# A change to a kernel

A Trainium2 kernel in Tile for eight cores. Each change is traced through the code before it is run; then its result is given, and at the end why.

## The inputs

From the reference program:

~~~python
D_MODEL = 1024
BATCH = 1
SEQ = 1024
DEPTH = 1
GRID_W = 64
HEAD_DIM = 64
N_HEADS_DIL = 8
N_HEADS_NA = 8
WIDTH_DIL = N_HEADS_DIL * HEAD_DIM
WIDTH_NA = N_HEADS_NA * HEAD_DIM
DIL_PATTERNS = ((128, 1), (512, 4), (2048, 16))
QUERY_BLOCK = 64
NA_ROWS_MAX = 8
NA_COLS = 16
T5_BUCKETS = 32
T5_MAX_DISTANCE = 1024
D_FF = 2816
CONV_WIDTH = 3
RMS_EPS = 1e-6
IN_SPLITS = (WIDTH_DIL, WIDTH_DIL, WIDTH_DIL, WIDTH_NA, WIDTH_NA, WIDTH_NA, D_MODEL, D_MODEL)
IN_COLS = sum(IN_SPLITS)
kernel_name = "hybrid_dilated_neighbourhood_gated_encoder"
_drawn_inputs = setup_float32
def setup_float32(seed: int = 0) -> dict:
    key = jax.random.key(0)
    ks = jax.random.split(key, 20)
    f32 = jnp.float32
    nrm = lambda k, shape, s: (jax.random.normal(k, shape, f32) * s)
    return {
        "x": nrm(ks[0], (BATCH, SEQ, D_MODEL), 1.0),
        "c": nrm(ks[1], (BATCH, D_MODEL), 1.0),
        "w_ada": nrm(ks[2], (DEPTH, D_MODEL, 6 * D_MODEL), D_MODEL ** -0.5),
        "b_ada": nrm(ks[3], (DEPTH, 6 * D_MODEL), 0.02),
        "g_mix": 1.0 + nrm(ks[4], (DEPTH, D_MODEL), 0.02),
        "w_in": nrm(ks[5], (DEPTH, D_MODEL, IN_COLS), D_MODEL ** -0.5),
        "rel_bias": nrm(ks[6], (T5_BUCKETS, N_HEADS_DIL), 0.5),
        "na_rpb": nrm(ks[7], (DEPTH, N_HEADS_NA, 2 * NA_ROWS_MAX - 1, 2 * NA_COLS - 1), 0.5),
        "w_branch_dil": nrm(ks[8], (DEPTH, WIDTH_DIL, D_MODEL), WIDTH_DIL ** -0.5),
        "w_branch_na": nrm(ks[9], (DEPTH, WIDTH_NA, D_MODEL), WIDTH_NA ** -0.5),
        "w_out": nrm(ks[10], (DEPTH, D_MODEL, D_MODEL), D_MODEL ** -0.5),
        "g_ffn": 1.0 + nrm(ks[11], (DEPTH, D_MODEL), 0.02),
        "w_up": nrm(ks[12], (DEPTH, D_MODEL, 2 * D_FF), D_MODEL ** -0.5),
        "conv_w": nrm(ks[13], (DEPTH, CONV_WIDTH, 2 * D_FF), CONV_WIDTH ** -0.5),
        "conv_b": nrm(ks[14], (DEPTH, 2 * D_FF), 0.01),
        "w_down": nrm(ks[15], (DEPTH, D_FF, D_MODEL), D_FF ** -0.5),
        "g_final": 1.0 + nrm(ks[16], (D_MODEL,), 0.02),
    }
def setup_float32(seed=0):
    import zlib
    import numpy as np
    out = dict(_drawn_inputs(seed))
    spreads = {}
    factors = {'g_mix': 8.0, 'g_ffn': 4.053, 'conv_b': 21.502, 'g_final': 8.289}
    for name, (base, spread) in spreads.items():
        noise = np.random.default_rng([zlib.crc32(name.encode()), seed]).standard_normal(out[name].shape)
        drawn = base * np.exp(spread * noise) if base else spread * noise
        out[name] = __import__('jax').numpy.asarray(drawn.astype(out[name].dtype))
    for name, factor in factors.items():
        out[name] = (out[name] * factor).astype(out[name].dtype)
    return out
def setup_inputs():
    return {k: jnp.asarray(v).astype(jnp.bfloat16) for k, v in setup_float32(0).items()}
~~~

## The kernel

This version passes the check below. Parts that the changes do not touch are left out, as marked.

~~~python
import math
import numpy as np
import concourse.bass as bass
import concourse.tile as tile
from concourse import mybir
from concourse.libnrt import PhysicalAddress, get_dma_mask_from_physical, logical_to_physical_core_id
DT = mybir.dt
BF = DT.bfloat16
F32 = DT.float32
F32R = DT.float32r
ALU = mybir.AluOpType
AF = mybir.ActivationFunctionType
AX = mybir.AxisListType
ET = mybir.EngineType
# ... lines 15 to 37 left out
def _consts():
# ... lines 39 to 56 left out
    out["identb"] = ident.astype(b)
    out["flip"] = np.ascontiguousarray(ident[::-1]).astype(b)
# ... lines 59 to 70 left out
    for qg in range(2):
        row = 8 * qg + qr
        start = np.clip(row - 4, 0, 8)
        kr = np.arange(12) + (0 if qg == 0 else 4)
        rm[:, qg] = np.where((kr[None] >= start[:, None]) & (kr[None] < start[:, None] + 8), 0.0, NEG)
    cm = np.zeros((128, 3, 32), np.float32)
    for i, (q0, k0) in enumerate(((0, 0), (16, 8), (48, 32))):
        col = q0 + qc
        start = np.clip(col - 8, 0, 48)
        kc = k0 + np.arange(32)
# ... lines 81 to 87 left out
    res["cbf"] = np.concatenate(
        [out["identb"], out["flip"], out["namask"], out["selT"].reshape(128, 512)], 1
# ... lines 90 to 94 left out
def kernel(tc, ins, outs):
    nc = tc.nc
    V, A, G, P, S = nc.vector, nc.scalar, nc.gpsimd, nc.tensor, nc.sync
# ... lines 98 to 109 left out
    pid_a = A.partition_id()
    par_a = A.snap(pid_a % 2)
    par_g = G.snap(G.partition_id() % 2)
    es = ExitStack()
    with es:
        W = es.enter_context(tc.sbuf_pool(name="W", bufs=1))
        D = es.enter_context(tc.tile_pool(name="D", bufs=1, space=bass.MemoryType.DRAM))
        PS = es.enter_context(tc.psum_pool(name="PS", bufs=1))
        def psA(shape, dtype, name):
            return PS.tile(shape, dtype, name=name, tag="A", bufs=5)
        def psB(shape, dtype, name):
            return PS.tile(shape, dtype, name=name, tag="A", bufs=5)
        def psG(shape, dtype, name):
            return PS.tile(shape, dtype, name=name, tag="G", bufs=1)
        def psO(shape, dtype, name):
            return PS.tile(shape, dtype, name=name, tag="O", bufs=2)
# ... lines 126 to 135 left out
        A.activation(warm[:, 0:1], epst[0:1, :], AF.Tanh)
        def inv_rms(dst, parts, n):
            V.tensor_reduce(parts[:, n : n + 1], parts[:, 0:n], axis=AX.X, op=ALU.add)
            A.activation(dst[:], parts[:, n : n + 1], AF.Sqrt, scale=1.0 / 1024, bias=epst[:])
            V.reciprocal(dst[:], dst[:])
# ... lines 141 to 149 left out
        phA = tc.alloc_tile_pool(name="phA", bufs=1)
        vec = W.tile([24, 128], BF, name="vec")
        A.dma_start(out=vec[0:8, :], in_=ins["c"][0].rearrange("(k p) -> k p", p=128))
        cbf = W.tile([128, 888], BF, name="cbf")
        A.dma_start(out=cbf[:], in_=C["cbf"][:, :])
        identb, flipb, namask = cbf[:, 0:128], cbf[:, 128:256], cbf[:, 256:376]
        selT = cbf[:, 376:888].rearrange("p (r q) -> p r q", r=4)
        wa1 = W.tile([128, 8, 256], BF, name="wa1", tag="wa")
        for k in range(0, 8, 4):
            S.dma_start(
                out=wa1[:, k : k + 4, :],
                in_=w_ada[128 * k : 128 * k + 512, bass.ds(pid_s * 256, 256)].rearrange("(k p) c -> p k c", p=128),
            )
        badar = phA.tile([1, 768], BF, name="badar")
        S.dma_start(out=badar[:, 0:256], in_=ins["b_ada"][:, bass.ds(pid_s * 256, 256)])
# ... lines 165 to 179 left out
        G.memset(relb[32:34, :], 1.0)
        rp0 = W.tile([24, 64], BF, name="rp0")
        G.memset(rp0[:], 0.0)
        G.dma_start(out=rp0[4:19, 16:47], in_=ins["na_rpb"][0, 0])
        G.dma_start(out=relb[0:32, :], in_=ins["rel_bias"][:, :])
        onehot = phA.tile([34, N1 + N2], BF, name="onehot", tag="tb")
        G.dma_start(out=onehot[:], in_=C["onehot"][:, :])
        rscr = D.tile([24, 64], BF, name="rscr")
        G.dma_start(out=rscr[:], in_=rp0[:])
# ... lines 189 to 193 left out
        ones1 = W.tile([1, 2], BF, name="ones1")
        V.memset(ones1[:, 0:1], 1.0)
        V.memset(ones1[:, 1:2], 0.0)
        onesf = W.tile([128, 128], F32, name="onesf")
        V.memset(onesf[:], 1.0)
        def colvec(i, name):
            pv_ = psB([128, 8 * i], BF, "pv" + name)
            P.transpose(pv_[:], vec[0 : 8 * i, :], identb[0 : 8 * i, 0 : 8 * i])
            cv_ = W.tile([128, 8 * i], F32, name="cv" + name)
            V.tensor_copy(cv_[:], pv_[:])
            return cv_
        colc = colvec(1, "c")
        th = W.tile([128, 8], F32, name="th")
        A.activation(th[:], colc[:], AF.Tanh, scale=0.5)
        thc = W.tile([128, 8], F32, name="thc")
        V.scalar_tensor_tensor(thc[:], th[:], 1.0, colc[:], op0=ALU.add, op1=ALU.mult)
# ... lines 210 to 230 stand in the diff
                d = r ^ k
                send(c1, n1, arm, r, d, ada1[:, 2 * r : 2 * r + 2], ada1s[:], c1.sems[0], c1.sems[3])
        c1.wait_inc(c1.sems[0], 96, acquire=[ada1[:]], expected_ns=2000)
        V.tensor_copy(xt[0:1, 3, 0:1], ada1s[0:1, 0:1])
        colg = colvec(3, "g")
        S.dma_start(out=xt[:, 3, :], in_=x_d[384:512, :])
        S.dma_start(out=cf32[:, 0:128], in_=C["cf32"][:, 0:128])
        load_wq((2, 3, 4, 5))
        for t in range(4, 8):
            S.dma_start(out=xt[:, t, :], in_=x_d[128 * t : 128 * t + 128, :])
        S.dma_start(out=cf32[:, 128:644], in_=C["cf32"][:, 128:644])
        S.dma_start(out=xown[:], in_=x_d[bass.ds(pid_s * 128, 128), :])
        S.dma_start(out=badar[:, 256:768], in_=ins["b_ada"][:, bass.ds(pid_s * 512 + 2048, 512)])
# ... lines 244 to 253 left out
                in_=ins["conv_b"][0, bass.ds(off, 1408)].rearrange("(f p) -> f p", p=128),
            )
        hmk = W.tile([128, 2], F32, name="hmk")
        S.dma_start(out=hmk[:], in_=C["halomask"][bass.ds(pid_s, 1), :].to_broadcast([128, 2]))
        G.dma_start(
            out=Zf[:], in_=_ap(rscr[:], 0, [[64, 8], [1, 16], [1, 1024]]),
        )
        brow = phA.tile([1, N1 + N2], BF, name="brow", tag="ta")
        for i, (a0, n) in enumerate(((0, N1), (N1, N2))):
            pb = psB([1, n], F32, f"pbr{i}")
            P.matmul(pb[:], lhsT=relb[:], rhs=onehot[:, a0 : a0 + n], start=True, stop=True)
# ... lines 265 to 271 stand in the diff
        )
        xT = W.tile([128, 8, 1024], F32R, name="xT", tag="big2")
        ss = W.tile([128, 9], F32, name="ss")
        rstd = W.tile([128, 9], F32, name="rstd")
        P1 = phA.tile([128, 8, 256], BF, name="P1")
        rstdb = phA.tile([128, 1024], F32, name="rstdb", tag="t4")
        def square_sum(src, col, on_act):
            if on_act:
                A.activation(P1[:, 0:4, :].rearrange("p a b -> p (a b)"), src, AF.Square, accum_out=ss[:, col : col + 1])
            else:
                V.tensor_tensor_reduce(
                    P1[:, 4:8, :].rearrange("p a b -> p (a b)"), src, src, scale=1.0, scalar=0.0, op0=ALU.mult, op1=ALU.add,
                    accum_out=ss[:, col : col + 1],
                )
        def stats(lo, hi, name):
            A.activation(ss[:, lo:hi], ss[:, lo:hi], AF.Sqrt, scale=1.0 / 1024, bias=epst[:])
            V.reciprocal(rstd[:, lo:hi], ss[:, lo:hi])
        def transpose_x(h):
            for kp in range(4):
                pt = psA([128, 2, 512], BF, f"ptx{h}_{kp}")
                for kk in range(2):
                    k = 2 * kp + kk
                    for q in range(4):
                        P.transpose(
                            pt[:, kk, 128 * q : 128 * q + 128], xt[:, 4 * h + q, 128 * k : 128 * k + 128], identb
                        )
                dst = xT[:, 2 * kp : 2 * kp + 2, 512 * h : 512 * h + 512]
                if kp % 2 == 0:
                    A.copy(dst, pt[:])
                else:
                    V.tensor_copy(dst, pt[:])
# ... lines 303 to 309 left out
        def spread_rstd(h):
            pr = psB([128, 512], F32, f"pr{h}")
            for q in range(4):
                P.matmul(
                    pr[:, 128 * q : 128 * q + 128],
                    lhsT=rstd[:, 4 * h + q : 4 * h + q + 1].to_broadcast([128, 128]), rhs=identf, start=True, stop=True,
                )
            A.copy(rstdb[:, 512 * h : 512 * h + 512], pr[:])
        V.tensor_copy(P1[0:1, 0, 0:1], siluc[0:1, 0, 0:1])
        A.activation(warm[:, 2:3], siluc[0:1, 0, 0:1], AF.Sqrt, scale=0.0)
# ... lines 320 to 322 left out
        V.scalar_tensor_tensor(aco[:], ada1[:, 8:16], 1.0, colg[:, 8:16], op0=ALU.add, op1=ALU.mult)
        wqr = W.tile([128, 8, 384], F32R, name="wqr", tag="bwA")
        def fold(ct, e):
            for kh in range(2):
                ks, cs_ = slice(4 * kh, 4 * kh + 4), slice(128 * ct, 128 * ct + 128)
                e.tensor_tensor(
                    wqr[:, ks, cs_], wqb[:, ks, cs_], aco[:, ks].unsqueeze(2).to_broadcast([128, 4, 128]), op=ALU.mult
                )
        fold(0, V)
        fold(1, G)
# ... lines 333 to 337 left out
        qT = phA.tile([128, 1024], F32R, name="qT")
        kT = phA.tile([128, 1024], F32R, name="kT")
        vT = phA.tile([128, 1024], BF, name="vT")
        bq = W.tile([128, 3], F32, name="bq")
        def qkv(h, ct):
            sl = slice(512 * h, 512 * h + 512)
            pq = psB([128, 512], F32, f"pq{h}{ct}")
            for k in range(8):
                P.matmul(
                    pq[:], lhsT=wqr[:, k, 128 * ct : 128 * ct + 128], rhs=xT[:, k, sl],
                    start=(k == 0), stop=(k == 7),
                )
            if h == 0 and ct == 0:
                spread_rstd(0)
                pbq = psO([128, 3, 2], F32, "pbq")
                for c_ in range(3):
                    for k in range(8):
                        P.matmul(
                            pbq[:, c_, :], lhsT=wqb[:, k, 128 * c_ : 128 * c_ + 128], rhs=bhl[:, k, :],
                            start=(k == 0), stop=(k == 7), skip_group_check=True,
# ... lines 358 to 363 stand in the diff
                A.activation(qT[0:64, sl], tq[0:64, :], AF.Identity, scale=0.125, bias=bq[0:64, 0:1])
                A.activation(
                    qT[64:128, sl].rearrange("d (b r c) -> d r b c", b=4, c=16),
                    tq[64:128, :].rearrange("d (r b c) -> d r b c", b=4, c=16), AF.Identity, scale=0.125,
                    bias=bq[64:128, 0:1],
                )
            else:
                A.activation((kT if ct == 1 else vT)[:, sl], tq[:], AF.Identity, bias=bq[:, ct : ct + 1])
        qkv(0, 0)
        qkv(0, 1)
        token_squares(1)
        transpose_x(1)
        token_stats(1)
# ... lines 377 to 383 stand in the diff
            (Zf[:, 0:512], 512, Z[:, 0:8, :].rearrange("p a b -> p (a b)")),
            (Zf[:, 512:1024], 512, Z[:, 8:16, :].rearrange("p a b -> p (a b)")),
        )
        def flip_bias(i):
            src, n, dst = flips[i]
            pfl = psB([128, n], F32, f"pfl{i}")
            P.matmul(pfl[:], lhsT=flipb, rhs=src, start=True, stop=True)
            A.copy(dst, pfl[:])
        xho = phA.tile([128, 1024], BF, name="xho", tag="xh")
        V.tensor_scalar(xho[:], xown[:], rstd[:, 8:9], None, op0=ALU.mult)
        pxo = psB([128, 8, 128], BF, "pxo")
        for k in range(8):
            P.transpose(pxo[:, k, :], xho[:, 128 * k : 128 * k + 128], identb)
        hown = phA.tile([128, 8, 128], BF, name="hown")
        for k in range(8):
            V.tensor_scalar(
                hown[:, k, :], pxo[:, k, :], aco[:, k : k + 1], ada1[:, k : k + 1], op0=ALU.mult, op1=ALU.add
            )
        flip_bias(0)
        qkv(1, 0)
        qkv(1, 1)
        for i in range(1, 4):
            flip_bias(i)
        nab = phA.tile([128, 2, 3, 12, 32], BF, name="nab")
        for qg in range(2):
            e0 = 4 if qg == 0 else 0
            eng = G
            for ci, sh in enumerate((0, -8, -16)):
                dst = nab[:, qg, ci, :, :]
                eng.tensor_tensor(
                    dst, Z[:, e0 : e0 + 12, 16 + sh : 48 + sh],
                    namask[:, 12 * qg : 12 * qg + 12].unsqueeze(2).to_broadcast([128, 12, 32]), op=ALU.add,
                )
                eng.tensor_tensor(
                    dst, dst,
                    namask[:, 24 + 32 * ci : 56 + 32 * ci].unsqueeze(1).to_broadcast([128, 12, 32]), op=ALU.add,
# ... lines 420 to 427 left out
        wa2 = W.tile([128, 8, 512], BF, name="wa2", tag="wa")
        S.dma_start(
            out=wa2[:], in_=w_ada[:, bass.ds(pid_s * 512 + 2048, 512)].rearrange("(k p) c -> p k c", p=128)
# ... lines 431 to 438 left out
        for i, nm_ in enumerate(("w_branch_dil", "w_branch_na")):
# ... lines 440 to 442 left out
                    in_=ins[nm_][0, 128 * k : 128 * k + 256, :].rearrange("(k p) c -> p k c", p=128),
                )
        tg = W.tile([128, 16, 128], BF, name="tg")
        gate_ps = {}
        def gate_step(c):
            q, j = c // 4, c % 4
            if j == 0:
                gate_ps[q] = psG([128, 4, 128], F32, f"pg{q}")
            pg = gate_ps[q]
            for k in range(8):
                P.matmul(
# ... lines 454 to 461 stand in the diff
        cv = W.tile([128, 88], F32, name="cv")
        V.tensor_copy(cv[:], pcv[:])
        Vd = phA.tile([128, 19, 64], BF, name="Vd", tag="tc")
        Vn = phA.tile([128, 16, 64], BF, name="Vn", tag="tb")
        starts = [0, 128] + [64 + 128 * i for i in range(7)] + [768, 896]
        vN = phA.tile([128, 4, 16, 32], BF, name="vN", tag="t4")
        def v_dil():
            pvd = psB([128, 16, 64], BF, "pvd")
            for i, k0 in enumerate(starts):
                P.transpose(pvd[:, i, :], vT[0:64, k0 : k0 + 128], identb[0:64, 0:64])
            V.tensor_copy(Vd[:, 0:11, :], pvd[:, 0:11, :])
            pvc = psB([128, 16, 64], BF, "pvc")
            for i in range(8):
                r, kb = i // 2, i % 2
                P.transpose(
                    pvc[:, i, :], vT[0:64, :].rearrange("d (l r) -> d r l", r=4)[:, r, 128 * kb : 128 * kb + 128],
                    identb[0:64, 0:64],
                )
            V.tensor_copy(Vd[:, 11:19, :], pvc[:, 0:8, :])
        def v_na():
            for cb, c0 in enumerate((0, 8, 24, 32)):
                G.tensor_copy(
                    vN[64:128, cb, :, :], vT[64:128, :].rearrange("d (r c) -> d r c", c=64)[:, :, c0 : c0 + 32]
                )
        def v_na2():
            pvn = psB([128, 16, 64], BF, "pvn")
            for i in range(16):
                g_, cb = i // 4, i % 4
                P.transpose(
                    pvn[:, i, :], vN[64:128, cb, 4 * g_ : 4 * g_ + 4, :].rearrange("d r c -> d (r c)"),
                    identb[64:128, 64:128],
                )
            V.tensor_copy(Vn[:], pvn[:])
        nm = W.tile([128, 24], F32, name="nm")
        ll = W.tile([128, 24], F32, name="ll")
        P2 = phA.tile([128, 8, 256], BF, name="P2")
        Pn = phA.tile([128, 8, 384], BF, name="Pn", tag="td")
        def softmax_piece(ps_ap, bias_ap, dst, col, n):
            sb = phA.tile([128, n], F32, name=f"sb{col}", tag="sb", bufs=4)
            V.tensor_tensor_reduce(
                sb[:], ps_ap, bias_ap, scale=-1.0, scalar=3.0e38, op0=ALU.add, op1=ALU.min,
                accum_out=nm[:, col : col + 1],
            )
            A.activation(
# ... lines 506 to 691 stand in the diff
            for k in range(8):
                d = r ^ k
                for br in range(2):
                    send(
# ... lines 696 to 703 stand in the diff
        a2 = W.tile([128, 8], F32, name="a2")
        V.scalar_tensor_tensor(a2[:], ada2[:, 16:24], 1.0, colg[:, 16:24], op0=ALU.add, op1=ALU.mult)
        par_ = psB([32, 128], F32, "par_")
        P.transpose(par_[:], ada2[:], identf)
        arow = W.tile([32, 128], BF, name="arow")
        V.tensor_copy(arow[:], par_[:])
        gscr = D.tile([32, 128], BF, name="gscr")
        G.dma_start(out=gscr[:], in_=arow[:])
        phA.release()
        cc_stack.close()
        ph3 = tc.alloc_tile_pool(name="ph3", bufs=1)
# ... lines 715 to 723 left out
        for i in range(2):
            G.dma_start(out=gb[:, i, :], in_=_ap(gscr[:], 24 * 128 * i, [[0, 128], [1, 1024]]))
        wup = W.tile([128, 8, 2, 1408], BF, name="wup", tag="big2")
        def load_up(f0, f1, gate):
            cs_ = slice(128 * f0, 128 * f1)
            V.tensor_copy(wup[0:1, 0, 0, 128 * f0 : 128 * f0 + 1], gate)
            for k in range(0, 8, 4):
                for hf in range(2):
                    S.dma_start(
                        out=wup[:, k : k + 4, hf, cs_],
                        in_=w_up[
                            128 * k : 128 * k + 512, bass.ds(par_s * 1408 + (2816 * hf + 128 * f0), 128 * (f1 - f0))
# ... lines 736 to 740 left out
        G.dma_start(out=gfb[:], in_=_ap(ins["g_final"][:], 0, [[0, 128], [1, 1024]]))
        mg = ph3.tile([128, 8, 128], BF, name="mg")
        for q in range(2):
            py = []
            for br in range(2):
                pp = psA([128, 4, 128], F32, f"py{q}{br}")
                for j in range(4):
                    c = 4 * q + j
                    for k in range(4):
                        P.matmul(
                            pp[:, j, :], lhsT=wb[:, 4 * br + k, 128 * c : 128 * c + 128], rhs=oall[:, 4 * br + k, :],
                            start=(k == 0), stop=(k == 3), skip_group_check=True,
                        )
                py.append(pp)
            ma = ph3.tile([128, 512], BF, name=f"ma{q}", tag="ma")
            mb = ph3.tile([128, 512], BF, name=f"mb{q}", tag="mb")
            for br, mm in ((0, ma), (1, mb)):
                V.scalar_tensor_tensor(
                    mm[:], tg[:, 8 * br + 4 * q : 8 * br + 4 * q + 4, :].rearrange("p a b -> p (a b)"), 1.0,
                    py[br][:].rearrange("p a b -> p (a b)"), op0=ALU.add, op1=ALU.mult,
                )
            V.tensor_tensor(mg[:, 4 * q : 4 * q + 4, :].rearrange("p a b -> p (a b)"), ma[:], mb[:], op=ALU.add)
        A.activation(warm[:, 1:2], mg[0:1, 0, 0:1], AF.Sqrt, scale=0.0)
# ... lines 764 to 766 left out
        for q in range(2):
            sl = slice(512 * q, 512 * q + 512)
            pw = psB([128, 512], F32, f"pw{q}")
            for k in range(8):
                P.matmul(pw[:], lhsT=mg[:, k, :], rhs=wo[:, k, sl], start=(k == 0), stop=(k == 7))
            for i, (c0, c1_) in enumerate(((0, 512),) if q == 0 else ((0, 256), (256, 512))):
                sp, n_ = slice(512 * q + c0, 512 * q + c1_), c1_ - c0
                V.scalar_tensor_tensor(x2[:, sp], pw[:, c0:c1_], 0.5, gb[:, 0, sp], op0=ALU.mult, op1=ALU.mult)
                V.tensor_tensor(x2[:, sp], x2[:, sp], xown[:, sp], op=ALU.add)
                jk = ph3.tile([128, 512], BF, name=f"jq{q}{i}", tag="jk")
                A.activation(jk[:, 0:n_], x2[:, sp], AF.Square, accum_out=s2[:, q + i : q + i + 1])
                G.tensor_copy(x2b[:, sp], x2[:, sp])
# ... lines 779 to 781 left out
        V.tensor_scalar(dg2[:], identb, r2[:], None, op0=ALU.mult)
        h2own = ph3.tile([128, 8, 130], BF, name="h2own")
        for e_ in (0, 129):
            G.memset(h2own[:, :, e_ : e_ + 1], 0.0)
        for q in range(2):
            ph = psA([128, 4, 128], F32, f"ph{q}")
            for j in range(4):
                c = 4 * q + j
                P.matmul(ph[:, j, :], lhsT=x2b[:, 128 * c : 128 * c + 128], rhs=dg2[:], start=True, stop=True)
            for j in range(4):
                c = 4 * q + j
                if c % 2 == 0:
                    A.activation(
                        h2own[:, c, 1:129], ph[:, j, :], AF.Identity,
                        bias=ada2[:, 8 + c : 9 + c], scale=a2[:, c : c + 1],
                    )
                else:
                    V.tensor_scalar(
                        h2own[:, c, 1:129], ph[:, j, :], a2[:, c : c + 1],
                        ada2[:, 8 + c : 9 + c], op0=ALU.mult, op1=ALU.add,
                    )
        A.activation(warm[:, 2:3], r2[0:1, :], AF.Gelu_apprx_tanh)
        hs = ph3.tile([128, 2, 8], BF, name="hs")
        for i, tk in enumerate((1, 128)):
            V.tensor_scalar(
                hs[:, i, :], h2own[:, :, tk], hmk[:, i : i + 1], None, op0=ALU.mult
            )
        for arm in tc.SwitchCoreId([ET.Pool], n=128):
# ... lines 810 to 814 left out
        V.tensor_copy(h2all[:, bass.ds(par_v, 1), :, :], h2own[:].unsqueeze(1))
# ... lines 816 to 835 left out
        for f in range(11):
            res = []
            for hf in range(2):
                pu = (psA if hf == 0 else psB)([128, 2, 130], F32, f"pu{f}{hf}")
                for k in range(8):
                    P.matmul(
# ... lines 842 to 844 left out
                y = ph3.tile([128, 2, 128], F32, name=f"y{f}{hf}", tag="y", bufs=4)
                ci = 44 * hf + f
                A.activation(
                    y[:], pu[:, :, 1:129], AF.Identity, scale=cv[:, ci + 11 : ci + 12], bias=cv[:, ci + 33 : ci + 34]
                )
                V.scalar_tensor_tensor(y[:], pu[:, :, 0:128], cv[:, ci : ci + 1], y[:], op0=ALU.mult, op1=ALU.add)
                V.scalar_tensor_tensor(y[:], pu[:, :, 2:130], cv[:, ci + 22 : ci + 23], y[:], op0=ALU.mult, op1=ALU.add)
                res.append(y)
            ge = ph3.tile([128, 2, 128], F32, name=f"ge{f}", tag="ge", bufs=2)
            A.activation(ge[:], res[1][:], AF.Gelu_apprx_tanh)
            V.tensor_tensor(
                act[:, :, f, :], ge[:], res[0][:], op=ALU.mult,
            )
            G.tensor_copy(aown[:, f, :].unsqueeze(1), act[:, bass.ds(par_g, 1), f, :])
        for arm in tc.SwitchCoreId([ET.Pool], n=128):
# ... lines 860 to 864 left out
        pd = [psO([128, 512], F32, f"pd{q}") for q in range(2)]
        for half in range(2):
            for q in range(2):
                for kt in range(11 * half, 11 * half + 11):
                    lhs = aown[:, kt, :] if kt < 11 else apeer[:, kt - 11, :]
                    P.matmul(
                        pd[q][:], lhsT=lhs, rhs=wdn[:, kt, 512 * q : 512 * q + 512], start=(kt == 0), stop=(kt == 21),
                        skip_group_check=True,
                    )
        A.activation(warm[:, 3:4], act[0:1, 0, 10, 0:1], AF.Sqrt, scale=0.0)
        x3g = ph3.tile([128, 1024], F32, name="x3g")
        pieces = ((0, 512), (512, 768), (768, 1024))
        for i, (c0, c1_) in enumerate(pieces):
            sl = slice(c0, c1_)
            V.tensor_tensor(x3[:, sl], pd[c0 // 512][:, c0 % 512 : c0 % 512 + c1_ - c0], gb[:, 1, sl], op=ALU.mult)
# ... lines 880 to 888 left out
        for arm in tc.SwitchCoreId([ET.Pool, ET.SP], n=128):
            r = arm.logical % 8
            for q in range(2):
                sl = slice(512 * q, 512 * q + 512)
                if r != 0:
                    send(c2, n2, arm, r, 0, fin[:, r - 1, sl], fo[:, sl], c2.sems[3 + q], c2.sems[5])
                else:
                    c2.wait_inc(c2.sems[3 + q], 80, acquire=[fin[:, :, sl]], expected_ns=2000)
# ... lines 897 to 900 left out
~~~

## The check

Each version is built for the chip and then run in the instruction-level simulator with its race detector on. The run must end, and the outputs must be finite and agree with the reference within bounds. A version can fail by a data race, a semaphore race, a deadlock, NaN or inf, wrong values, a read of memory that it has not written, or a refusal by the build. The simulator fills memory that was never written with NaN and refuses most reads of bytes that still belong to an earlier tile. Tile gives a tile its slot at its first write; tiles of one tag take their slots in the order in which the code first writes them, while other ready work may be reordered; a deadlock over slots is found when the kernel is built.

## Change 1, to the kernel above

~~~diff
--- before.py
+++ after.py
@@ -210,21 +210,23 @@
         siluc = W.tile([128, 8, 2], BF, name="siluc")
         V.tensor_scalar(siluc[:, :, 0], thc[:], 0.5, None, op0=ALU.mult)
         V.scalar_tensor_tensor(siluc[:, :, 1], thc[:], 0.5, siluc[:, :, 0], op0=ALU.mult, op1=ALU.subtract)
-        def ada_part(wt, nb, b0, dst, name):
-            pa_ = psB([128, nb, 2], F32, name)
-            for i in range(nb):
-                for k in range(8):
-                    P.matmul(
-                        pa_[:, i, :], lhsT=wt[:, k, 128 * i : 128 * i + 128], rhs=siluc[:, k, :],
-                        start=(k == 0), stop=False, skip_group_check=True,
-                    )
+        def ada_columns(pa_, wt, i, b0):
+            for k in range(8):
                 P.matmul(
-                    pa_[:, i, :], lhsT=badar[0:1, b0 + 128 * i : b0 + 128 * i + 128], rhs=ones1[:],
-                    start=False, stop=True, skip_group_check=True,
-                )
+                    pa_[:, i, :], lhsT=wt[:, k, 128 * i : 128 * i + 128], rhs=siluc[:, k, :],
+                    start=(k == 0), stop=False, skip_group_check=True,
+                )
+            P.matmul(
+                pa_[:, i, :], lhsT=badar[0:1, b0 + 128 * i : b0 + 128 * i + 128], rhs=ones1[:],
+                start=False, stop=True, skip_group_check=True,
+            )
+        def ada_sum(pa_, dst):
             V.tensor_reduce(dst[:], pa_[:], axis=AX.X, op=ALU.add)
         ada1s = W.tile([128, 2], F32, name="ada1s")
-        ada_part(wa1, 2, 0, ada1s, "pa1")
+        pa1 = psB([128, 2, 2], F32, "pa1")
+        for i in range(2):
+            ada_columns(pa1, wa1, i, 0)
+        ada_sum(pa1, ada1s)
         for arm in tc.SwitchCoreId([ET.Pool], n=128):
             r = arm.logical % 8
             for k in range(8):
@@ -265,7 +267,7 @@
             A.copy(brow[:, a0 : a0 + n], pb[:])
         scr = D.tile([1, N1 + N2], BF, name="scr")
         G.dma_start(out=scr[:], in_=brow[:])
-        skew = phA.tile([128, 896], BF, name="skew")
+        skew = phA.tile([128, 896], BF, name="skew", tag="sk")
         G.dma_start(out=skew[:, 0:384], in_=_ap(scr[:], 0, [[1, 128], [1, 384]]))
         G.dma_start(
             out=skew[:, 384:896].rearrange("p (b u) -> p b u", b=2), in_=_ap(scr[:], N1 + 128, [[1, 128], [-128, 2], [1, 256]])
@@ -358,6 +360,11 @@
                         )
                 V.tensor_reduce(bq[:], pbq[:], axis=AX.X, op=ALU.add)
                 V.tensor_scalar(bq[:, 0:1], bq[:, 0:1], 0.125, None, op0=ALU.mult)
+            if ct == 2:
+                return pq
+            qkv_evac(h, ct, pq)
+        def qkv_evac(h, ct, pq):
+            sl = slice(512 * h, 512 * h + 512)
             tq = phA.tile([128, 512], F32, name=f"tq{h}{ct}", tag="sb", bufs=4)
             V.tensor_tensor(tq[:], pq[:], rstdb[:, sl], op=ALU.mult)
             if ct == 0:
@@ -377,7 +384,7 @@
         spread_rstd(1)
         b1 = phA.tile([128, 384], BF, name="b1")
         b2 = phA.tile([128, 2, 256], BF, name="b2")
-        Z = phA.tile([128, 16, 64], BF, name="Z")
+        Z = phA.tile([128, 16, 64], BF, name="Z", tag="tz")
         flips = (
             (skew[:, 0:384], 384, b1[:]),
             (skew[:, 384:896], 512, b2[:].rearrange("p a b -> p (a b)")),
@@ -454,8 +461,8 @@
                     pg[:, j, :], lhsT=wg[:, k, 128 * c : 128 * c + 128], rhs=hown[:, k, :],
                     start=(k == 0), stop=(k == 7), skip_group_check=True,
                 )
-            if j == 3:
-                A.activation(tg[:, 4 * q : 4 * q + 4, :], pg[:], AF.Tanh, scale=0.5)
+        def gate_tanh(q):
+            A.activation(tg[:, 4 * q : 4 * q + 4, :], gate_ps[q][:], AF.Tanh, scale=0.5)
         ada2s = W.tile([128, 4], F32, name="ada2s")
         pcv = psB([128, 88], BF, "pcv")
         P.transpose(pcv[:], cvr[:], identb[0:88, 0:88])
@@ -506,186 +513,255 @@
                 dst, sb[:], AF.Exp, scale=-1.0, bias=nm[:, col : col + 1], accum_out=ll[:, col : col + 1]
             )
         k0s = [0] + [128 * t - 64 for t in range(1, 7)] + [768]
-        for tp in range(4):
-            ps_ = psA([128, 2, 256], F32, f"s1_{tp}")
+        q4 = qT[0:64, :].rearrange("d (l r) -> d r l", r=4)
+        k4 = kT[0:64, :].rearrange("d (l r) -> d r l", r=4)
+        sc = {}
+        def mm_1(tp):
+            ps_ = sc["1", tp] = psA([128, 2, 256], F32, f"s1_{tp}")
             for j in range(2):
                 t = 2 * tp + j
                 P.matmul(
                     ps_[:, j, :], lhsT=qT[0:64, 128 * t : 128 * t + 128], rhs=kT[0:64, k0s[t] : k0s[t] + 256],
                     start=True, stop=True,
                 )
+        def sm_1(tp):
             for j in range(2):
                 t = 2 * tp + j
                 u0 = k0s[t] - 128 * t + 64 + 64
-                softmax_piece(ps_[:, j, :], b1[:, u0 : u0 + 256], P1[:, t, :], t, 256)
-            if tp == 1:
-                qkv(0, 2)
-            if tp == 3:
-                qkv(1, 2)
-        q4 = qT[0:64, :].rearrange("d (l r) -> d r l", r=4)
-        k4 = kT[0:64, :].rearrange("d (l r) -> d r l", r=4)
-        for r in range(4):
-            ps_ = psA([128, 2, 256], F32, f"s2_{r}")
+                softmax_piece(sc["1", tp][:, j, :], b1[:, u0 : u0 + 256], P1[:, t, :], t, 256)
+        def mm_2(r):
+            ps_ = sc["2", r] = psA([128, 2, 256], F32, f"s2_{r}")
             for qb in range(2):
                 P.matmul(
                     ps_[:, qb, :], lhsT=q4[:, r, 128 * qb : 128 * qb + 128], rhs=k4[:, r, :], start=True, stop=True
                 )
+        def sm_2(r):
             for qb in range(2):
-                softmax_piece(ps_[:, qb, :], b2[:, qb, :], P2[:, 2 * r + qb, :], 8 + 2 * r + qb, 256)
-            gate_step(r)
-        v_na()
-        v_dil()
+                softmax_piece(sc["2", r][:, qb, :], b2[:, qb, :], P2[:, 2 * r + qb, :], 8 + 2 * r + qb, 256)
         kn = kT[64:128, :].rearrange("d (r c) -> d r c", c=64)
         rn = phA.tile([128, 8], F32, name="rn")
-        def na_scores(b):
+        def mm_n(b):
             qg, cb = b // 4, b % 4
             c0 = (0, 8, 24, 32)[cb]
-            ci = (0, 1, 1, 2)[cb]
-            ps_ = psA([128, 12, 32], F32, f"s3_{b}")
+            ps_ = sc["n", b] = psA([128, 12, 32], F32, f"s3_{b}")
             P.matmul(
                 ps_[:], lhsT=qT[64:128, 128 * b : 128 * b + 128],
                 rhs=kn[:, 4 * qg : 4 * qg + 12, c0 : c0 + 32], start=True, stop=True,
             )
+        def sm_n(b):
+            qg, ci = b // 4, (0, 1, 1, 2)[b % 4]
             softmax_piece(
-                ps_[:].rearrange("p a b -> p (a b)"), nab[:, qg, ci, :, :].rearrange("p a b -> p (a b)"),
+                sc["n", b][:].rearrange("p a b -> p (a b)"), nab[:, qg, ci, :, :].rearrange("p a b -> p (a b)"),
                 Pn[:, b, :], 16 + b, 384,
             )
-            V.reciprocal(rn[:, b : b + 1], ll[:, 16 + b : 17 + b])
-        O = [psO([128, 512], F32, f"O{i}") for i in range(2)]
         started = set()
-        def pv(half, lo, cols_ap, lhsT, rhs):
+        def put(half, lo, cols_ap, lhsT):
             key = (half, lo)
             P.matmul(
-                cols_ap, lhsT=lhsT, rhs=rhs, start=key not in started, stop=True, skip_group_check=True,
+                cols_ap, lhsT=lhsT, rhs=identb, start=key not in started, stop=True, skip_group_check=True,
             )
             started.add(key)
-        diags = {}
-        dga = phA.tile([128, 8, 128], BF, name="dga", tag="xh")
-        dgc = phA.tile([128, 8, 128], BF, name="dgc", tag="ta")
-        def diag(fac, key):
-            if key not in diags:
-                if key[0] == "n":
-                    dg = phA.tile([128, 128], BF, name=f"dg{key}", tag="dg", bufs=7)[:]
-                elif key[0] == "a":
-                    dg = dga[:, int(key[1:]), :]
-                else:
-                    dg = dgc[:, 2 * int(key[1]) + int(key[2]), :]
-                (G if key[0] == "n" else V).tensor_scalar(dg, identb, fac, None, op0=ALU.mult)
-                diags[key] = dg
-            return diags[key]
-        def flip(pieces, idx):
-            n = len(pieces)
-            pt = psB([128, 4, 128], F32, f"pt{idx}")
-            for j, (pap, fac, nmz) in enumerate(pieces):
-                dg = diag(fac, nmz)
-                P.matmul(pt[:, j, :], lhsT=pap, rhs=dg, start=True, stop=True)
-            sbt = phA.tile([128, 4, 128], BF, name=f"sbt{idx}", tag="sbt", bufs=4)
-            if idx % 2 == 0:
-                V.tensor_copy(sbt[:, 0:n, :], pt[:, 0:n, :])
+        units = [("1", t) for t in range(4)] + [("2", r) for r in range(4)] + [("n", b) for b in range(8)]
+        flipped, sbts, acc = {}, {}, {}
+        def mm(i):
+            kind, t = units[i]
+            {"1": mm_1, "2": mm_2, "n": mm_n}[kind](t)
+        def sm(i):
+            kind, t = units[i]
+            {"1": sm_1, "2": sm_2, "n": sm_n}[kind](t)
+        def flip(i):
+            kind, t = units[i]
+            if kind == "n":
+                pieces = [Pn[:, t, 128 * g : 128 * g + 128] for g in range(3)]
             else:
-                A.copy(sbt[:, 0:n, :], pt[:, 0:n, :])
-            return sbt
-        on = [O[i][64:128, :].rearrange("d (r c) -> d r c", c=64) for i in range(2)]
-        def na_pv(b):
-            qg, cb = b // 4, b % 4
-            sbt = flip([(Pn[:, b, 128 * kg : 128 * kg + 128], rn[:, b : b + 1], f"n{b}") for kg in range(3)], b)
-            for kg in range(3):
-                pv(qg, 64, on[qg][:, :, 16 * cb : 16 * cb + 16], Vn[:, 4 * (qg + kg) + cb, :], sbt[:, kg, :])
-        def dil1_pv(tp):
-            pieces = []
-            for j in range(2):
-                t = 2 * tp + j
-                for u in range(2):
-                    pieces.append((P1[:, t, 128 * u : 128 * u + 128], f1[:, t : t + 1], f"a{t}"))
-            sbt = flip(pieces, 8 + tp)
-            for j in range(2):
-                t = 2 * tp + j
-                for u in range(2):
-                    vi = starts.index(k0s[t] + 128 * u) if t in (0, 7) else 2 + (k0s[t] + 128 * u - 64) // 128
-                    pv(t // 4, 0, O[t // 4][0:64, 128 * (t % 4) : 128 * (t % 4) + 128], Vd[:, vi, :], sbt[:, 2 * j + u, :])
-        def dil2_pv(r):
-            pieces = []
-            for qb in range(2):
-                for kb in range(2):
-                    pieces.append(
-                        (P2[:, 2 * r + qb, 128 * kb : 128 * kb + 128], f2[:, 2 * r + qb : 2 * r + qb + 1], f"c{r}{qb}")
-                    )
-            sbt = flip(pieces, 12 + r)
-            for qb in range(2):
-                for kb in range(2):
-                    pv(
-                        qb, 0, O[qb][0:64, :].rearrange("d (l r) -> d r l", r=4)[:, r, :],
-                        Vd[:, 11 + 2 * r + kb, :], sbt[:, 2 * qb + kb, :],
-                    )
-        for b in range(4):
-            na_scores(b)
-            if b == 1:
-                ada_part(wa2, 4, 256, ada2s, "pa2")
-            gate_step(4 + b)
-            if b == 3:
-                v_na2()
-        with tc.high_priority():
-            C2 = phA.tile([128, 4, 2, 8], F32, name="C2")
+                pieces = [
+                    (P1 if kind == "1" else P2)[:, 2 * t + j, 128 * u : 128 * u + 128] for j in range(2) for u in range(2)
+                ]
+            pt = flipped[i] = psB([128, 4, 128], BF, f"pt{i}")
+            for j, piece in enumerate(pieces):
+                P.transpose(pt[:, j, :], piece, identb)
+        def copy(i):
+            n = 3 if units[i][0] == "n" else 4
+            sbts[i] = phA.tile([128, 4, 128], BF, name=f"sbt{i}", tag="sbt", bufs=6)
+            if i in on_act:
+                A.copy(sbts[i][:, 0:n, :], flipped[i][:, 0:n, :])
+            else:
+                V.tensor_copy(sbts[i][:, 0:n, :], flipped[i][:, 0:n, :])
+        on_act = {12, 14}
+        def pv(i):
+            kind, t = units[i]
+            if kind not in acc:
+                acc[kind] = psO([128, 8, 64], F32, "acc" + kind)
+            if kind == "n":
+                qg, cb = t // 4, t % 4
+                jobs = [(t, g, 3, Vn[:, 4 * (qg + g) + cb, :], g) for g in range(3)]
+            elif kind == "1":
+                jobs = []
+                for j in range(2):
+                    tt = 2 * t + j
+                    for u in range(2):
+                        k0 = k0s[tt] + 128 * u
+                        vi = starts.index(k0) if tt in (0, 7) else 2 + (k0 - 64) // 128
+                        jobs.append((tt, u, 2, Vd[:, vi, :], 2 * j + u))
+            else:
+                jobs = [
+                    (2 * t + qb, kb, 2, Vd[:, 11 + 2 * t + kb, :], 2 * qb + kb) for qb in range(2) for kb in range(2)
+                ]
+            for row, k, n, v_, j in jobs:
+                P.matmul(
+                    acc[kind][:, row, :], lhsT=sbts[i][:, j, :], rhs=v_, start=(k == 0), stop=(k == n - 1),
+                    skip_group_check=True,
+                )
+        O1r = phA.tile([128, 8, 64], F32, name="O1r", tag="xh")
+        Od = phA.tile([128, 2, 8, 64], BF, name="Od", tag="tz")
+        On = phA.tile([128, 8, 64], BF, name="On", tag="sk")
+        C2 = phA.tile([128, 4, 2, 8], F32, name="C2")
+        m2l2 = phA.tile([128, 16], F32, name="m2l2")
+        nM = phA.tile([128, 8], F32, name="nM")
+        dd = phA.tile([128, 16], F32, name="dd")
+        ee = phA.tile([128, 16], F32, name="ee")
+        la = phA.tile([128, 16], F32, name="la")
+        rL = phA.tile([128, 8], F32, name="rL")
+        f1 = phA.tile([128, 8], F32, name="f1")
+        f2n = phA.tile([128, 8], BF, name="f2n")
+        f2g = phA.tile([128, 4, 2, 4], F32, name="f2g")
+        f2 = phA.tile([128, 8], F32, name="f2")
+        oT = phA.tile([128, 1024], BF, name="oT", tag="ta")
+        held = {}
+        def merge_a():
             for w_, srcv in ((0, nm), (1, ll)):
                 V.tensor_tensor(
                     C2[:, :, w_, :].rearrange("p r (q g) -> p r q g", g=4),
                     srcv[:, 8:16].rearrange("p (r q) -> p r q", q=2).unsqueeze(3).to_broadcast([128, 4, 2, 4]),
                     gmask.unsqueeze(1).unsqueeze(1).to_broadcast([128, 4, 2, 4]), op=ALU.mult,
                 )
-            pm = psB([128, 16], F32, "pm")
+            pm = held["pm"] = psB([128, 16], F32, "pm")
             for r in range(4):
                 P.matmul(
                     pm[:], lhsT=sel[:, r, :], rhs=C2[:, r, :, :].rearrange("p a b -> p (a b)"),
                     start=(r == 0), stop=(r == 3),
                 )
-            m2l2 = phA.tile([128, 16], F32, name="m2l2")
-            V.tensor_copy(m2l2[:], pm[:])
-            nM = phA.tile([128, 8], F32, name="nM")
+        def merge_b():
+            V.tensor_copy(m2l2[:], held["pm"][:])
             V.tensor_tensor(nM[:], nm[:, 0:8], m2l2[:, 0:8], op=ALU.min)
-            dd = phA.tile([128, 16], F32, name="dd")
             V.tensor_tensor(dd[:, 0:8], nM[:], nm[:, 0:8], op=ALU.subtract)
             V.tensor_tensor(dd[:, 8:16], nM[:], m2l2[:, 0:8], op=ALU.subtract)
-            ee = phA.tile([128, 16], F32, name="ee")
             A.activation(ee[:], dd[:], AF.Exp)
-            la = phA.tile([128, 16], F32, name="la")
+        def merge_c():
             V.tensor_tensor(la[:, 0:8], ee[:, 0:8], ll[:, 0:8], op=ALU.mult)
             V.tensor_tensor(la[:, 8:16], ee[:, 8:16], m2l2[:, 8:16], op=ALU.mult)
-            rL = phA.tile([128, 8], F32, name="rL")
             V.tensor_tensor(rL[:], la[:, 0:8], la[:, 8:16], op=ALU.add)
             V.reciprocal(rL[:], rL[:])
-            f1 = phA.tile([128, 8], F32, name="f1")
+            V.tensor_tensor(f2n[:], ee[:, 8:16], rL[:], op=ALU.mult)
             V.tensor_tensor(f1[:], ee[:, 0:8], rL[:], op=ALU.mult)
-            f2n = phA.tile([128, 8], BF, name="f2n")
-            V.tensor_tensor(f2n[:], ee[:, 8:16], rL[:], op=ALU.mult)
-            pf = psB([128, 4, 8], F32, "pf")
+            pf = held["pf"] = psB([128, 4, 8], F32, "pf")
             for r in range(4):
                 P.matmul(pf[:, r, :], lhsT=selT[:, r, :], rhs=f2n[:], start=True, stop=True)
-            f2g = phA.tile([128, 4, 2, 4], F32, name="f2g")
+        def scale_rows(eng, dst, src, fac, lo, hi):
+            eng.tensor_tensor(
+                dst[:, lo:hi, :], src[:, lo:hi, :], fac[:, lo:hi].unsqueeze(2).to_broadcast([128, hi - lo, 64]),
+                op=ALU.mult,
+            )
+        def merge_d():
             V.tensor_tensor(
-                f2g[:], pf[:].rearrange("p r (q g) -> p r q g", g=4),
+                f2g[:], held["pf"][:].rearrange("p r (q g) -> p r q g", g=4),
                 gmask.unsqueeze(1).unsqueeze(1).to_broadcast([128, 4, 2, 4]), op=ALU.mult,
             )
-            f2 = phA.tile([128, 8], F32, name="f2")
             V.tensor_reduce(f2[:].rearrange("p (r q) -> p r q", q=2), f2g[:], axis=AX.X, op=ALU.add)
-        for b in range(4, 8):
-            na_scores(b)
-            if b >= 6:
-                dil1_pv(b - 6)
-        dil1_pv(2)
-        dil1_pv(3)
-        for b in range(4):
-            na_pv(2 * b)
-            dil2_pv(b)
-            na_pv(2 * b + 1)
+            scale_rows(G, Od[:, 0, :, :], O1r, f1, 0, 8)
+            scale_rows(V, Od[:, 1, :, :], acc["2"], f2, 0, 8)
+        def put_dil():
+            held["O"] = [psO([128, 512], F32, "O0"), psB([128, 512], F32, "O1")]
+            for t in range(8):
+                put(t // 4, 0, held["O"][t // 4][0:64, 128 * (t % 4) : 128 * (t % 4) + 128], Od[:, 0, t, :])
+            for qb in range(2):
+                for r in range(4):
+                    put(
+                        qb, 0, held["O"][qb][0:64, :].rearrange("d (l r) -> d r l", r=4)[:, r, :], Od[:, 1, 2 * r + qb, :]
+                    )
+        def put_na(qg):
+            V.reciprocal(rn[:, 4 * qg : 4 * qg + 4], ll[:, 16 + 4 * qg : 20 + 4 * qg])
+            scale_rows(V, On, acc["n"], rn, 4 * qg, 4 * qg + 4)
+            on = held["O"][qg][64:128, :].rearrange("d (r c) -> d r c", c=64)
+            for cb in range(4):
+                put(qg, 64, on[:, :, 16 * cb : 16 * cb + 16], On[:, 4 * qg + cb, :])
+            (A.copy if qg == 0 else V.tensor_copy)(oT[:, 512 * qg : 512 * qg + 512], held["O"][qg][:])
+        def do_ada2():
+            pa2 = psB([128, 4, 2], F32, "pa2")
+            for i in range(4):
+                ada_columns(pa2, wa2, i, 256)
+            ada_sum(pa2, ada2s)
+        manual = tc.manual_schedule(engines={ET.PE, ET.DVE, ET.Activation})
+        manual.__enter__()
+        mm(0)
+        mm(1)
+        mm(2)
+        sm(0)
+        sm(1)
+        pv0 = qkv(0, 2)
+        sm(2)
+        flip(0)
+        mm(3)
+        qkv_evac(0, 2, pv0)
+        pv1 = qkv(1, 2)
+        flip(1)
+        copy(0)
+        sm(3)
+        qkv_evac(1, 2, pv1)
+        v_na()
+        mm(4)
+        copy(1)
+        sm(4)
+        flip(2)
+        mm(5)
+        copy(2)
+        v_dil()
+        flip(3)
+        gate_step(0)
+        for i in range(5, 19):
+            if i + 1 < 16:
+                mm(i + 1)
+            if i >= 6 and i - 2 < 16:
+                flip(i - 2)
+            if i < 16:
+                sm(i)
+            if i - 2 < 16:
+                copy(i - 2)
+            if i == 8:
+                merge_a()
+            if i == 9:
+                merge_b()
+                v_na2()
+            if i == 10:
+                merge_c()
+            if i == 11:
+                merge_d()
+            if i == 12:
+                do_ada2()
+            if i == 13:
+                put_dil()
+            for j in {5: (0,), 6: (1, 2), 7: (3, 4)}.get(i, (i - 3,) if 8 <= i <= 18 else ()):
+                pv(j)
+            if i == 7:
+                A.copy(O1r[:], acc["1"][:])
+            if 6 <= i <= 14:
+                gate_step(i - 5)
+                if (i - 5) % 4 == 3:
+                    gate_tanh((i - 5) // 4)
+            if i == 15:
+                put_na(0)
+        put_na(1)
+        for c in range(10, 16):
+            gate_step(c)
+            if c % 4 == 3:
+                gate_tanh(c // 4)
+        manual.__exit__(None, None, None)
         for arm in tc.SwitchCoreId([ET.Pool], n=128):
             r = arm.logical % 8
             for k in range(8):
                 d = r ^ k
                 send(c1, n1, arm, r, d, ada2[:, 4 * r : 4 * r + 4], ada2s[:], c1.sems[1], c1.sems[3])
         c1.wait_inc(c1.sems[1], 96, acquire=[ada2[:]], expected_ns=2000)
-        oT = phA.tile([128, 1024], BF, name="oT", tag="ta")
-        V.tensor_copy(oT[:, 0:512], O[0][:])
-        A.copy(oT[:, 512:1024], O[1][:])
         for arm in tc.SwitchCoreId([ET.Pool], n=128):
             r = arm.logical % 8
             p0 = 64 * (r % 2)
@@ -696,8 +772,6 @@
                         c1, n1, arm, r, d, oall[p0 : p0 + 64, 4 * br + r // 2, :],
                         oT[64 * br : 64 * br + 64, 128 * d : 128 * d + 128], c1.sems[2], c1.sems[3],
                     )
-        for c in range(8, 16):
-            gate_step(c)
         c1.wait_inc(c1.sems[2], 192, acquire=[oall[:]], expected_ns=2000)
         assert len(set(n1)) == 1
         c1.wait_inc(c1.sems[3], n1[0], acquire_for_writing=[oT[:], ada1s[:], ada2s[:]], block_collective=True)
~~~

### Trace

1. Hunks in order.
 - `ada_part` becomes `ada_columns` plus `ada_sum`; `pa1` (PSUM tag A).
 - `skew` gets phA tag "sk".
 - `qkv` returns `pq` for `ct == 2`; `qkv_evac` holds the evacuation (`tq`, tag "sb", 4 bufs).
 - `Z` gets tag "tz".
 - The gate tanh becomes `gate_tanh(q)` (PSUM tag G, 1 buf).
 - Attention is rebuilt: 16 units through `mm`, `sm`, `flip`, `copy`, `pv`; accumulators `acc*` and `O0` on tag O (2 bufs), `O1` on tag A (5 bufs); `sbt` 4→6 bufs; `dga`, `dgc`, `dg` gone; `O1r` ("xh"), `Od` ("tz"), `On` ("sk"), `oT` ("ta") new or moved; manual order on PE, DVE and Activation.
 - The old `oT` copies and trailing gate steps are removed; sends and semaphore counts stand.

2. `ada_columns`. For `pa1`, i=0,1: eight matmuls, start at k=0, then the bias matmul with stop. Groups in the bank run one after another, so the next start clears bits only after the previous column is finished. `do_ada2` uses i=0..3 and offset 256, reaching `badar` 256..767, which the S DMA fills. Same arithmetic as before.

3. `qkv`. Calls (0,0), (0,1), (1,0), (1,1) still evacuate through `qkv_evac`, which recomputes `sl`. For ct=2 the caller does it: `pv0` is evacuated after `mm(3)`, `pv1` after `sm(3)`. Both precede `v_na()` and `v_dil()`, so all of `vT` has a writer ahead of its readers. `vN` shares "t4" with `rstdb`, whose last printed reader, `qkv_evac(1, 2, pv1)`, comes before it.

4. Does tag A run past five in the imposed order? Live tiles: `mm(0..2)` 3; `sm(0)`, `sm(1)` leave 1; `pv0` 2; `sm(2)` 1; `flip(0)` 2; `mm(3)` 3; evacuation 2; `pv1` 3; `flip(1)` 4 (pt0, s1_3, pq12, pt1); `copy(0)`, `sm(3)`, evacuation leave 1. `mm(4)` 2, then `copy(1)`, `sm(4)` 0; `flip(2)`, `mm(5)` 2; `copy(2)` 1; `pvd` and `pvc` drain themselves; `flip(3)` 2.
 Loop i=5: `mm(6)` 3, ending at 1. i=8: `pm` is held, ending at 2. i=9: `mm(10)`, `flip(7)` 4; `merge_b` frees `pm`, `pvn` drains. i=11: 4 with `pf`, freed by `merge_d`. From i=13 `O1` is held: i=14 peaks at 4. Never above five, and every release lies earlier in the order than the allocation needing it.

5. Tag O: `pbq`, acc1 (first write i=5), acc2 (`pv(4)`, i=7), accn (`pv(8)`, i=11), `O0` (i=13). Does accn find a slot? `A.copy(O1r[:], acc["1"][:])` stands at i=7, after `pv(3)` in that same trip, so acc1 is free. acc2's last reader is `merge_d` at i=11, so `O0` has a slot at i=13. `pd` later needs accn and `O0`, both read out by `put_na`. No slot cycle.
 Tag G: pg0 takes c=0..3, tanh at i=8; pg1 opens at c=4, i=9, tanh at i=12; pg2 opens at i=13, with c=10, 11 after the loop; pg3 follows its tanh. One slot suffices.

6. Is each piece ready? `flip(4)` at i=6 follows `sm(4)`; `copy(4)` is at i=6; `pv(4)` at i=7. Last: `flip(15)` and `copy(15)` at i=17, `pv(15)` at i=18. First: `copy(0..3)` precede `pv(0)` at i=5. At most four `sbt` are live, of six. For kind "n" only three of four slices are written, and `copy` takes 0:3 and `pv` reads g=0..2, so no unwritten byte is touched. `v_na2` at i=9 precedes `pv(8)`. `on_act` is bound before any call of `copy`.

7. Values. `flip` gives keys by queries; `pv` uses it as `lhsT` with V as `rhs`, giving [128 queries, 64], in `acc[kind][:, row, :]`, eight rows × 256 B = one 2 KiB bank. Kind "1": pieces j,u at 2j+u, jobs the same. Kind "2": row 2t+qb, V at 11+2t+kb, slice 2qb+kb; consistent with `P2`'s rows. Kind "n": Vn index 4*(qg+g)+cb, at most 15. Each row's matmuls are consecutive with start on k=0; a start clears bits, not data, per the Trainium skill's page "PSUM — Partial Sum Buffer", so finished rows survive.
 The normalisers `f1`, `f2`, `rn` are per query, on partitions, so scaling after the product equals the old scaling by diagonal matrices.

8. Merge timing. `merge_a` at i=8 needs nm and ll 8..15: `sm(4..7)` ended at i=7. `merge_b` reads `pm` one trip later; `merge_c` forms `f1`, `f2n`, `pf`; `merge_d` reads `pf` at i=11 and acc2 complete through `pv(7)` at i=10. GpSimd multiplies `O1r` and `f1` in SBUF only, legal; DVE has one PSUM input, acc2.

9. `put`. `Od[:, 0, t, :]` as lhsT [128,64] with `identb` gives [64,128] on partitions 0..63. Half 0: t=0 starts, t=1..3 write other columns with cleared bits and overwrite; then the r-strided matmuls touch every column and accumulate. Half 1 likewise. `put_na` starts at partition 64: that page's zero region is the written quadrants, here 2 and 3, so could it erase the dilated sum? No: quadrants 0 and 1 keep data and bits. cb=0..3 cover 4×16 columns of each row of 64.
 `put_na(0)` at i=15 reads accn rows 0..3, complete at i=14 with `pv(11)`; ll 16..19 from `sm(8..11)`. PE's next accn write, `pv(13)` at i=16, is in the same bank as that DVE read; both are accesses of one tile, and the tile tracking serialises same-bank pairs of two engines. `put_na(1)` follows `pv(15)`.

10. Reused slots. `On` 1024 B follows `skew` 1792 B, last read by `flip_bias`; `Od` 2048 B follows `Z` 2048 B, whose printed readers are the `nab` ops; `O1r` 2048 B follows `xho` 2048 B, read by the `pxo` transposes; `oT` follows `brow`. Space: `sbt` +2048 B, `dg` −1792 B, net +256 B. Left-out readers of these tags cannot be seen.

11. Communication. Sends of `ada2s` and `oT` follow the writers; `oT` is written by ACT in half 0 and DVE in half 1 before the Pool sends, and `acquire_for_writing` still names it. Increment and wait counts are untouched. Rebinding `mm` in the later merge loop happens after its last call.

12. No fault is found. The riskiest access is the accumulator rotation on the two O slots under a fixed order; `A.copy(O1r[:], acc["1"][:])` at i=7 and `merge_d` at i=11 close it. The remaining doubt is `manual_schedule` itself, whose rules are not printed. The forecast is a pass.

Verdict before the run: it passes the check (chance of passing: 82 in 100).

### Result

The version passed the check.

## Why change 1 passed

A near version read memory that it had not written, or went out of bounds:

~~~text
concourse.bass_interp.WorkerFailure: Worker process crashed during simulation: 1 (exit code 1), 2 (exit code 1), 3 (exit code 1), 4 (exit code 1), 5 (exit code 1), 6 (exit code 1), 7 (exit code 1), 8 (exit code 1)
Worker 1 raised RuntimeError: Attempt to read data for psum tensor acc2_1793 (id: 51) accessed memory that's potentially conflicting with
- pbq_1343 (line 125, id: 12)
(The other workers' errors are in this exception's `raised`, and on stderr.)
~~~

From that version to this one:

~~~diff
--- before.py
+++ after.py
@@ -741,5 +741,5 @@
             if i == 13:
                 put_dil()
-            for j in {5: (0,), 6: (1, 2), 7: (3,)}.get(i, (i - 3,) if 8 <= i <= 18 else ()):
+            for j in {5: (0,), 6: (1, 2), 7: (3, 4)}.get(i, (i - 3,) if 8 <= i <= 18 else ()):
                 pv(j)
             if i == 7:
~~~

The easiest break was the hand-written trip table for `pv`. The general rule `(i - 3,) if 8 <= i <= 18 else ()` begins at unit 5, so units 0 to 4 must come from the dictionary. `{5: (0,), 6: (1, 2), 7: (3, 4)}` names all five, and trips 8 to 18 add units 5 to 15: sixteen calls, each unit once.

The near version had `7: (3,)`. Unit 4 is `("2", 0)`, whose jobs write rows 0 and 1 of `acc["2"]`; they were never written. The tile was then first written by `pv(5)`, rows 2 and 3. `merge_d` still scales rows 0 to 7 of `acc["2"]`. On tag O with two bufs, `pbq` comes first, `acc1` second, and `acc2` takes the slot of `pbq`. `pbq` is `[128, 3, 2]` in F32, 24 bytes, inside row 0 of `acc2` (256 bytes). The message names this pair: a read of `acc2` over bytes still those of `pbq`. It does not name the reader; `scale_rows(V, Od[:, 1, :, :], acc["2"], f2, 0, 8)` is the only read of `acc["2"]` in the printed code.

The rule comes from the check as stated: most reads of bytes that still belong to an earlier tile are refused. In the passing version `pv(4)` runs at trip 7 and `pv(7)` at trip 10, before `merge_d` at trip 11.

On a chip. No chip run of this version is shown, and a pass in the simulator leaves that open.

The trace in hindsight. The forecast was right. Steps 5 and 8 decided it: step 5 places acc2's first write at "`pv(4)`, i=7", and step 8 has it complete "through `pv(7)` at i=10", ahead of `merge_d`. The trace read the trip table correctly but did not single it out; step 12 named the slot rotation as the riskiest access instead, on the same tiles.

Recounted: tag A peaks at four of five, `sbt` at four of six, space net +256 bytes. 

Step 10 rested on left-out readers of reused tags, and step 12 left `manual_schedule` open. The pass settles both for the simulator: the build accepted the order, and no conflict was reported.

To carry over. When a software-pipelined loop takes its first trips from a hand-written table and the rest from a formula, list every unit once across the seam, and check that each row of an accumulator in a reused slot is written before the whole-tile read.
